# A change to a kernel

A Trainium2 kernel in raw Bass. Each change is traced through the code before it is run; then its result is given, and at the end why.

## The inputs

From the reference program:

~~~python
D_MODEL = 1024
BATCH = 1
SEQ = 1024
DEPTH = 1
MEM_LEN = 256
MLA_HEADS = 8
MLA_NOPE = 64
MLA_ROPE = 32
MLA_V = 64
MLA_Q_RANK = 256
MLA_KV_RANK = 128
FOX_HEADS = 8
FOX_HEAD_DIM = 64
MIX_WIDTH = MLA_HEADS * MLA_V + FOX_HEADS * FOX_HEAD_DIM
IN_COLS = MLA_Q_RANK + MLA_KV_RANK + MLA_ROPE + 3 * FOX_HEADS * FOX_HEAD_DIM + FOX_HEADS
X_HEADS = 4
X_HEAD_DIM = D_MODEL // X_HEADS
N_EXPERTS = 32
TOP_K = 4
D_EXPERT = D_MODEL
SWIGLU_LIMIT = 7.0
SWIGLU_ALPHA = 1.702
ROPE_THETA = 10000.0
Q_BLOCK = 128
EPS = 1e-6
kernel_name = "hymba_mla_fox_memxattn_moe"
_drawn_inputs = setup_inputs
def setup_inputs(seed: int = 0) -> dict:
    key = jax.random.key(seed)
    ks = jax.random.split(key, 32)
    f32 = jnp.float32
    L = DEPTH
    nrm = lambda k, shape, fan_in: jax.random.normal(k, shape, f32) * (fan_in ** -0.5)
    gain = lambda k, shape: 1.0 + 0.02 * jax.random.normal(k, shape, f32)
    small = lambda k, shape: 0.01 * jax.random.normal(k, shape, f32)
    return {
        "x": jax.random.normal(ks[0], (BATCH, SEQ, D_MODEL), f32),
        "mem": jax.random.normal(ks[1], (BATCH, MEM_LEN, D_MODEL), f32),
        "ln_mix": gain(ks[2], (L, D_MODEL)),
        "w_in": nrm(ks[3], (L, D_MODEL, IN_COLS), D_MODEL),
        "q_norm": gain(ks[4], (L, MLA_Q_RANK)),
        "w_q_up": nrm(ks[5], (L, MLA_Q_RANK, MLA_HEADS * (MLA_NOPE + MLA_ROPE)), MLA_Q_RANK),
        "kv_norm": gain(ks[6], (L, MLA_KV_RANK)),
        "w_kv_up": nrm(ks[7], (L, MLA_KV_RANK, MLA_HEADS * (MLA_NOPE + MLA_V)), MLA_KV_RANK),
        "b_forget": jax.random.uniform(ks[8], (L, FOX_HEADS), f32, minval=1.0, maxval=4.0),
        "g_out_mla": gain(ks[9], (L, MLA_HEADS * MLA_V)),
        "g_out_fox": gain(ks[10], (L, FOX_HEADS * FOX_HEAD_DIM)),
        "w_o": nrm(ks[11], (L, MIX_WIDTH, D_MODEL), MIX_WIDTH),
        "ln_cross": gain(ks[12], (L, D_MODEL)),
        "mem_norm": gain(ks[13], (L, D_MODEL)),
        "w_xq": nrm(ks[14], (L, D_MODEL, D_MODEL), D_MODEL),
        "w_mem_kv": nrm(ks[15], (L, D_MODEL, 2 * D_MODEL), D_MODEL),
        "w_xo": nrm(ks[16], (L, D_MODEL, D_MODEL), D_MODEL),
        "ln_ffn": gain(ks[17], (L, D_MODEL)),
        "w_router": nrm(ks[18], (L, D_MODEL, N_EXPERTS), D_MODEL),
        "b_router": small(ks[19], (L, N_EXPERTS)),
        "w_gate_up": nrm(ks[20], (L, N_EXPERTS, D_MODEL, 2 * D_EXPERT), D_MODEL),
        "b_gate_up": small(ks[21], (L, N_EXPERTS, 2 * D_EXPERT)),
        "w_down": nrm(ks[22], (L, N_EXPERTS, D_EXPERT, D_MODEL), D_EXPERT),
        "b_down": small(ks[23], (L, N_EXPERTS, D_MODEL)),
        "ln_final": gain(ks[24], (D_MODEL,)),
    }
def setup_inputs(seed=0):
    import zlib
    import numpy as np
    out = dict(_drawn_inputs(seed))
    spreads = {}
    factors = {'ln_cross': 5.987,
     'mem_norm': 4.406,
     'b_gate_up': 39.974,
     'b_down': 45.84,
     'ln_final': 8.115,
     'ln_ffn': 5.517,
     'b_router': 6.986}
    for name, (base, spread) in spreads.items():
        noise = np.random.default_rng([zlib.crc32(name.encode()), seed]).standard_normal(out[name].shape)
        drawn = base * np.exp(spread * noise) if base else spread * noise
        out[name] = __import__('jax').numpy.asarray(drawn.astype(out[name].dtype))
    for name, factor in factors.items():
        out[name] = (out[name] * factor).astype(out[name].dtype)
    return out
~~~

## The kernel

This version passes the check below. Parts that the changes do not touch are left out, as marked.

~~~python
from contextlib import ExitStack
import concourse.bass as bass
import numpy as np
from concourse import mybir
F32 = mybir.dt.float32
BF16 = mybir.dt.bfloat16
I32 = mybir.dt.int32
U32 = mybir.dt.uint32
ALU = mybir.AluOpType
ACT = mybir.ActivationFunctionType
AX = mybir.AxisListType.X
P = 128
EPS = 1e-6
MASKED = -1e30
class Handoff:
    def __init__(self, sem, name):
        self.full = sem(name + "_full")
        self.free = sem(name + "_free")
        self.base = 0
    def after(self, fills):
        later = object.__new__(Handoff)
        later.full, later.free, later.base = self.full, self.free, self.base + fills
# ... lines 23 to 26 left out
    S.T, S.D = x.shape[1:]
    S.NT, S.KD = S.T // P, S.D // P
    S.M = mem.shape[1]
    S.MT = S.M // P
    S.QR, S.KR, S.RO = 256, 128, 32
    S.H, S.DN, S.DV = 8, 64, 64
    S.DQ = S.DN + S.RO
    S.FW = S.H * S.DV
    S.LAT = S.QR + S.KR + S.RO + S.H
    S.IN = S.LAT + 3 * S.FW
    S.XH, S.XD = 4, S.D // 4
    S.E = w_router.shape[-1]
    S.TOP = 4
    S.CAP = 256
    S.MORE = S.T * S.TOP // (S.CAP + 1)
    S.ITEMS = S.E + S.MORE
    S.CLASSES = 6
    return S
def build(nc, S, a, out):
    T, D, NT, KD, H, FW, E, CAP = S.T, S.D, S.NT, S.KD, S.H, S.FW, S.E, S.CAP
    ctx = ExitStack()
    with ctx:
        def sem(name):
            return ctx.enter_context(nc.semaphore(name))
        base = (nc.sbuf_base + 63) // 64 * 64
# ... lines 52 to 60 left out
        keep = Region(0, 15)
        const = keep("const", [P, S.NCONST])
        ident, tri, mask = const[:, 0:P], const[:, P:2 * P], const[:, 2 * P:3 * P]
# ... lines 64 to 67 left out
        before_b = keep("before_b", [P, P], BF16)
        ones_b = keep("ones_b", [P, P], BF16)
        ones = keep("ones", [P, P])
        gains = keep("gains", [P, 4 * KD + 3 + KD])
        g_mix, g_cross, g_mem, g_ffn = (gains[:, k * KD:(k + 1) * KD] for k in range(4))
        g_lat, g_out = gains[:, 4 * KD:4 * KD + 3], gains[:, 4 * KD + 3:]
        bf_row = keep("bf_row", [P, H])
        br_row = keep("br_row", [P, E])
        key = keep("key", [P, NT, E])
        mv = keep("mv", [P, NT, 2], BF16)
# ... lines 78 to 85 stand in the diff
        spent_at = keep.at
        w_r_at = keep.at
        w_r = keep("w_r", [P, KD, E])
        ident_x, mask_x = (nc.alloc_sbuf_tensor_at(n, [P, P], BF16, offset=w_r_at + 2 * P * k)
                           for k, n in enumerate(("ident_x", "mask_x")))
        rn_t_at = keep.at
        rn_t = keep("rn_t", [P, KD, P])
        spent_end = keep.at
        lg = keep("lg", [P, NT, E])
        xscale = keep("xscale", [P, NT])
        cnt = keep("cnt", [P, E])
        bounds = keep("bounds", [P, S.CLASSES], I32)
        keep.at, keep_at = spent_at, keep.at
# ... lines 99 to 103 left out
        keep.at = keep_at
        h_res = Region(15, 47)("h_res", [P, NT, D])
# ... lines 106 to 204 left out
        part = r("part", [P, NT, E])
# ... lines 206 to 215 left out
        SLOTS = 6
        slots = [Region(95 + 16 * c, 111 + 16 * c)(f"slot{c}", [P, KD, 512]) for c in range(SLOTS)]
        r = Region(63, 95)
        act_t = r("act_t", [P, KD, CAP])
        y_t = r("y_t", [P, KD, CAP])
# ... lines 221 to 228 left out
        b_dn = r("b_dn", [P, E * KD])
        glu = [r(f"glu{b}", [P, CAP]) for b in range(2)]
        lin = [r(f"lin{b}", [P, CAP]) for b in range(2)]
        sig = [r(f"sig{b}", [P, CAP]) for b in range(2)]
# ... lines 233 to 236 left out
        sidx = r("sidx", [P, 4], I32)
        share = r("share", [P, 2])
        ov = r("ov", [P, 8, NQ])
# ... lines 240 to 250 stand in the diff
        def scratch(name, shape, dt=F32):
            return nc.dram_tensor(name, shape, dt, kind="Internal").ap()
        d_q = scratch("d_q", [H, S.DQ, T])
# ... lines 254 to 260 left out
        d_sum = scratch("d_sum", [T, D])
        d_gate = scratch("d_gate", [T * E, 1])
        bank = [ctx.enter_context(nc.psum_tensor(f"bank{b}", [P, 512], F32)) for b in range(4)]
        wide = [ctx.enter_context(nc.psum_tensor(f"wide{b}", [P, 1024], F32)) for b in range(2)]
# ... lines 265 to 269 left out
        pp2 = [wide[0][:, 0:512], wide[0][:, 512:1024]]
# ... lines 271 to 296 left out
        def b_groups():
            used, at_, plan, rows_ = [0, 0], 0, [], []
# ... lines 299 to 355 left out
        a_ss, a_rstd, a_lss, a_lrstd = sem("a_ss"), sem("a_rstd"), sem("a_lss"), sem("a_lrstd")
        a_xt, a_latn, a_latt = sem("a_xt"), sem("a_latn"), sem("a_latt")
        a_pu = [Handoff(sem, f"a_pu{b}") for b in range(2)]
        a_pc = Handoff(sem, "a_pc")
        a_fz, a_fl, a_logf = sem("a_fz"), sem("a_fl"), sem("a_logf")
        a_up, a_qk = sem("a_up"), sem("a_qk")
# ... lines 362 to 371 left out
        b_v, b_gain = sem("b_v"), sem("b_gain")
# ... lines 373 to 393 left out
        x_hnt, x_qx, x_h = sem("x_hnt"), sem("x_qx"), sem("x_h")
# ... lines 395 to 402 left out
        def x_use(kinds, kind, i):
# ... lines 404 to 407 left out
            first, second = (places.index((kind, u)) + 1 for u in (t, t + 1))
# ... lines 409 to 420 left out
        def further_blocks(eng, body, at_first, at_last, some=None):
            some = any_further(eng) if some is None else some
            with eng.If(some > 0):
                at_first()
                with eng.Fori(E, S.ITEMS) as i:
                    active = eng.value_load(items[0:1, 2, bass.ds(i, 1)], min_val=0, max_val=1)
                    with eng.If(active > 0):
                        body(i)
                barrier(eng, 5)
                at_last()
# ... lines 431 to 437 stand in the diff
        r_st = sem("r_st")
        r_rank = sem("r_rank")
# ... lines 440 to 444 left out
        e_left = sem("e_left")
        e_sidx, e_share = sem("e_sidx"), sem("e_share")
# ... lines 447 to 452 stand in the diff
        assert F_TILES[-1][1] == NT
        def apart(eng):
            eng.sem_inc(passed, 1)
# ... lines 456 to 459 left out
        def _(sp):
# ... lines 461 to 492 left out
            def store_qk(i):
# ... lines 494 to 499 left out
                sp.dma_start(d_k[:, S.DN:, now].rearrange("h d t -> d h t"),
                             st_kr[:, :].unsqueeze(1).to_broadcast([S.RO, H, P])).then_inc(a_st[KR_].free, 16)
# ... lines 502 to 536 left out
            def mix_store(h, hd, last=False):
                s = hd % 2
                sp.wait_ge(mix_full, mix_full_done + S.XH * h + hd + 1)
                sp.dma_start(d_vw[hd * S.M:(hd + 1) * S.M, bass.ds(h * MIX, MIX)].rearrange("(u m) n -> m u n", u=S.MT),
                             mix_out[last][s][:, :, :]).then_inc(mix_free[s], 16)
# ... lines 542 to 593 left out
                sp.dma_start(d_xn[t * P:(t + 1) * P, :], rn[:, t, :]).then_inc(r_st, 16)
            for t in range(NT):
                if t >= 2:
# ... lines 597 to 606 stand in the diff
            def expert_of(i):
                return sp.value_load(items[0:1, 0, bass.ds(i, 1)], min_val=0, max_val=E - 1)
            sp.wait_ge(r_st, 16 * NT)
            sp.wait_ge(r_chosen, LISTED)
            first = expert_of(0)
            load(slots[0][:, :, :], expert_part(0, first), e_w[0].full)
            sp.wait_ge(e_xg, 32)
# ... lines 614 to 622 stand in the diff
                    load(slots[c][:, :, :], expert_part(c, e), e_w[c].full)
            def sp_item(i):
                refill(i, expert_of(i))
            with sp.Fori(1, E) as i:
                sp_item(i)
            def rows_for_norm():
                for t in range(NT):
                    load(h_out[:, t, :], d_sum[t * P:(t + 1) * P, :], f_in[t])
            def normed_rows(first):
                for t in range(NT):
                    sp.wait_ge(f_o, first + t + 1)
# ... lines 634 to 644 left out
        def _(po):
# ... lines 646 to 659 left out
            po.tensor_copy(ident_b[:, :], ident).then_inc(init, 1)
# ... lines 661 to 664 left out
            po.tensor_tensor(before_b[:, :], tri, ident, ALU.subtract).then_inc(init, 1)
            po.wait_ge(a_ss, 1)
            power(mem_ss[:, 5:6], mem_ss[:, 4:5], D, 1).then_inc(a_rstd, 1)
            barrier(po, 1)
            def a_latent(i):
                po.wait_ge(a_lss, i + 1)
                apart(po)
                power(st_a[:, 6:7], st_a[:, 2:3], S.QR, 1)
                power(st_a[:, 7:8], st_a[:, 3:4], S.KR, 1).then_inc(a_lrstd, 1)
            def a_pre(i):
                po.wait_ge(a_ss, i + 1)
# ... lines 676 to 678 left out
                po.tensor_copy(rstd_a[:, bass.ds(i, 1)], st_a[:, 4:5]).then_inc(a_rstd, 1)
# ... lines 680 to 684 left out
            po.sem_inc(b_all.free, 1)
# ... lines 686 to 714 left out
            gain(W_O_FIRST, KD).then_inc(b_gain, 1)
# ... lines 716 to 723 left out
            po.sem_inc(x_row.free, 1)
# ... lines 725 to 735 left out
            def r_rows(i):
                po.wait_ge(x_h, i + 1)
# ... lines 738 to 763 left out
                        out=xg[:, hb, :], out_offset=None, in_=d_xn,
                        in_offset=bass.IndirectOffsetOnAxis(ap=gidx[:, hb:hb + 1], axis=0),
                        bounds_check=T - 1, oob_is_err=False).then_inc(e_xg, 16)
# ... lines 767 to 787 stand in the diff
                for hb in range(2):
                    po.indirect_dma_start(
                        out=share[:, hb:hb + 1], out_offset=None, in_=d_gate,
                        in_offset=bass.IndirectOffsetOnAxis(ap=sidx[:, 2 + hb:3 + hb], axis=0),
                        bounds_check=T * E - 1, oob_is_err=False).then_inc(e_share, 16)
            def scatter(i):
                po.wait_ge(e_y.full, i + 1)
                apart(po)
                for hb in range(2):
                    po.indirect_dma_start(
                        out=d_sum, out_offset=bass.IndirectOffsetOnAxis(ap=sidx[:, hb:hb + 1], axis=0),
                        in_=y_sb[:, hb, :], in_offset=None,
                        bounds_check=T - 1, oob_is_err=False, compute_op=ALU.add).then_inc(e_y.free, 16)
                po.wait_ge(e_y.free, 32 * (i + 1))
                po.sem_inc(e_left, 1)
            po.sem_inc(e_left, 1)
            gather(1)
            po.wait_ge(s_st, 16 * (NT + 1))
# ... lines 806 to 815 left out
            def norm_factors(first):
                for n, (t0, t1) in enumerate(F_TILES):
                    po.wait_ge(f_mean, f_mean_done + first + n + 1)
# ... lines 819 to 832 left out
            def put_last_rows():
# ... lines 834 to 838 left out
                po.sem_inc(e_left, 1)
# ... lines 840 to 846 left out
        def _(ac):
# ... lines 848 to 851 left out
            for t in range(S.MT):
                ac.wait_ge(m_rs, t + 1)
                ac.activation(mem_n[:, t, :], mem_sb[:, t, :], ACT.Copy, scale=mem_ss[:, 2 + t:3 + t]).then_inc(m_n, 1)
            ac.wait_ge(a_x.full, 16)
            ac.activation(wide[1][:, :], x_sb[:, :], ACT.Square, accum_out=mem_ss[:, 4:5])
            ac.drain().then_inc(a_ss, 1)
            ac.wait_ge(a_rstd, 1)
            ac.activation(x_sb[:, :], x_sb[:, :], ACT.Copy, scale=mem_ss[:, 5:6])
            ac.drain().then_inc(a_scaled, 1)
            ac.sem_inc(a_x.free, 1)
            barrier(ac, 1)
            for g in range(7):
                ac.sem_inc(a_st[g].free, A_STORES[g])
            for hd in (a_pc, *a_pu, *b_in, b_cneg, *b_s):
                ac.sem_inc(hd.free, 1)
            def a_pre(i):
                ac.wait_ge(a_x.full, 16 * (i + 1))
                ac.activation(sq_a[:, :], x_sb[:, :], ACT.Square, accum_out=st_a[:, 0:1])
                ac.drain().then_inc(a_ss, 1)
                ac.sem_inc(a_x.free, 1)
            def x_scaled(i):
                ac.wait_ge(a_rstd, i + 1)
# ... lines 874 to 876 left out
            def turned_out(gs, i):
                for g in gs:
# ... lines 879 to 881 left out
                    ac.activation(st_q[g][:, :, :], pt[b][0:top, :].rearrange("p (h t) -> p h t", h=4),
                                  ACT.Copy).then_inc(a_pt[b].free, 1)
                    ac.drain().then_inc(a_st[g].full, 1)
            def a_main(i, more):
                ac.wait_ge(a_fz, i + 1)
# ... lines 887 to 889 left out
                ac.drain().then_inc(a_lss, 1)
                ac.activation(fz[:, 2, :], fz[:, 1, :], ACT.Exp)
                ac.drain()
                ac.activation(fz[:, 3, :], fz[:, 2, :], ACT.Ln, bias=1.0).then_inc(a_fl, 1)
# ... lines 894 to 906 left out
                for g in range(2):
                    ac.wait_ge(a_pu[g].full, 2 * i + 1)
                    ac.activation(q_sb[:, hq * g:hq * (g + 1), :],
                                  bank_u(g)[:, 0:hq * S.DQ].rearrange("p (h c) -> p h c", h=hq),
                                  ACT.Copy, scale=-SCALE[0]).then_inc(a_pu[g].free, 1)
                ac.drain().then_inc(a_up, 1)
                ac.wait_ge(a_pu[0].full, 2 * i + 2)
                ac.wait_ge(a_st[KN].free, a_st_free(KN, i))
                ac.activation(st_kn.rearrange("p c t -> p (c t)"), bank_u(0), ACT.Copy).then_inc(a_pu[0].free, 1)
# ... lines 916 to 923 left out
                ac.activation(v_fox[:, bass.ds(i, 1), :].rearrange("p o c -> p (o c)"), pp[1][:, :],
                              ACT.Copy).then_inc(a_pp[1].free, 1)
# ... lines 926 to 943 left out
            def b_second(h, p, a_):
                y, i = B_PAIRS[p]
                if i >= 4:
                    b, k = B_PLAN[p][a_][1]
                    ac.wait_ge(b_pt[b].full, b_pt[b].base + B_PT[b] * h + k)
                    ac.activation(prob_t[0][a_][:, 4:i + 1, :].rearrange("p k t -> p (k t)"), pt[b][:, 0:(i - 3) * P],
                                  ACT.Copy).then_inc(b_pt[b].free, 1)
                    ac.drain().then_inc(b_pta, 1)
            def b_out(h, p):
# ... lines 953 to 955 left out
                ac.activation(o_t[:, bass.ds(h + y * HP, 1), i * P:(i + 1) * P].rearrange("p o t -> p (o t)"), pp[b][:, 0:P],
                              ACT.Copy).then_inc(b_po[b].free, 1)
# ... lines 958 to 980 left out
            for s in range(2):
                ac.sem_inc(mix_free[s], 16)
# ... lines 983 to 985 left out
            for hd in c_w:
                ac.sem_inc(hd.free, 1)
# ... lines 988 to 993 left out
            for hd in (x_s, *x_w):
                ac.sem_inc(hd.free, 1)
            def x_square(i):
                ac.wait_ge(x_h, i + 1)
# ... lines 998 to 1008 left out
            def x_queries(i):
                for g in range(2):
                    ac.wait_ge(x_pp[g].full, x_pp_use(g, i))
                    ac.activation(qx_t[:, 4 * g:4 * g + 4, :].rearrange("p k t -> p (k t)"), pp[g][:, :],
                                  ACT.Copy).then_inc(x_pp[g].free, 1)
                ac.drain().then_inc(x_qx, 1)
            def x_body(i, before, more=True):
                ac.wait_ge(x_nm, i + 1)
                apart(ac)
                for hh in range(S.XH):
                    e = ac.activation(px[:, hh, :], wide[0][:, hh * S.M:(hh + 1) * S.M], ACT.Exp,
                                      bias=st_x[:, 8 + hh:9 + hh], scale=xscale[:, bass.ds(i, 1)],
# ... lines 1021 to 1027 left out
                if before is not None:
                    r_rows(before)
# ... lines 1030 to 1034 left out
            x_body(NT - 1, NT - 2, False)
            x_square(NT - 1)
            r_rows(NT - 1)
# ... lines 1038 to 1058 stand in the diff
                for g in range(4):
                    b, k = g % 2, g // 2 + 1
                    ac.wait_ge(e_rows[b].full, rows_use(b, i, k, more_shares > 0))
                    hb, half_d = g // 2, g % 2
                    ac.activation(y_sb[:, hb, half_d * 512:(half_d + 1) * 512], wide[1][:, b * 512:(b + 1) * 512],
                                  ACT.Copy, scale=share[:, hb:hb + 1]).then_inc(e_rows[b].free, 1)
                ac.drain().then_inc(e_y.full, 1)
            def nothing_back():
                for b in range(2):
                    ac.wait_ge(e_rows[b].full, rows_use(b, -1, 2))
                    ac.sem_inc(e_rows[b].free, 1)
            def squares(tiles, use):
                for t in tiles:
# ... lines 1072 to 1078 stand in the diff
                    if m == 1 and before is not None:
                        rows_back(before)
                    if m == 1 and first:
                        nothing_back()
                    if last and m >= 6:
                        squares(((0, 1), (2, 3, 4, 5, 6, 7))[m - 6], 2)
                for m in range(KD):
                    b, k = (m // 2) % 2, m // 4 + 1
                    if m % 2 == 0:
                        ac.wait_ge(e_dn[b].full, 2 * i + k)
                    if last:
                        if m % 2 == 1:
                            ac.sem_inc(e_dn[b].free, 1)
# ... lines 1092 to 1118 stand in the diff
        def _(pe):
            def transposes(dst, srcs, idn):
                for j, s in enumerate(srcs):
                    m = pe.transpose(dst[0:s.shape[-1], j * P:j * P + s.shape[0]], s, idn)
                return m
            def product(dst, parts, n=None):
                n = n or len(parts)
                for k, (l, r_) in enumerate(parts):
# ... lines 1127 to 1132 left out
            for t in range(S.MT):
                pe.wait_ge(m_n, t + 1)
                for g in range(KD // 4):
                    b = n % 2
                    pe.wait_ge(m_pt[b].free, n // 2 + 1)
                    transposes(pt[b], [mem_n[:, t, (4 * g + j) * P:(4 * g + j + 1) * P] for j in range(4)],
                               ident).then_inc(m_pt[b].full, 1)
# ... lines 1140 to 1162 left out
            def turn(use, b, srcs):
                pe.wait_ge(a_pt[b].free, use)
                return transposes(pt[b], srcs, ident).then_inc(a_pt[b].full, 1)
# ... lines 1166 to 1182 left out
            def turn_queries(i):
                pe.wait_ge(a_qk, i + 1)
                for g in (Q0, Q1):
                    turn(a_st_use(g, i), A_ST[g][0], [q_sb[:, 4 * g + j, :] for j in range(4)])
            def a_tile(i, more):
                pe.wait_ge(a_xt, i + 1)
# ... lines 1189 to 1193 left out
                pe.wait_ge(a_latt, i + 1)
# ... lines 1195 to 1210 left out
                pe.wait_ge(a_logf, i + 1)
# ... lines 1212 to 1256 left out
            def turned(h, p, a_):
                i = B_PAIRS[p][1]
                pe.wait_ge(b_p[a_], NP * h + p + 1)
                for g, (b, k) in enumerate(B_PLAN[p][a_]):
                    pe.wait_ge(b_pt[b].free, b_pt[b].base + B_PT[b] * h + k)
                    transposes(pt[b], [prob[a_][:, j * P:(j + 1) * P] for j in range(4 * g, min(4 * g + 4, i + 1))],
                               ident).then_inc(b_pt[b].full, 1)
            def turned_sums(h, y):
# ... lines 1265 to 1267 left out
                transposes(pt[b], [rr[:, y * NP:(y + 1) * NP]], ident).then_inc(b_pt[b].full, 1)
# ... lines 1269 to 1334 left out
            def x_turn(i, kind):
                last = kind == "R" and isinstance(i, int) and i == NT - 1
# ... lines 1337 to 1369 left out
            def x_logits(i):
                pe.wait_ge(r_rnt, i + 1)
                pe.wait_ge(x_w[0].free, x_w_use(0, "L", i))
                product(wide[1][:, 0:E], [(rn_t[:, k, :], w_r[:, k, :]) for k in range(KD)]).then_inc(x_w[0].full, 1)
# ... lines 1374 to 1382 left out
            def x_body(i, before, done, ahead=2):
# ... lines 1384 to 1397 left out
                for g in range(2):
                    pe.wait_ge(x_pt[g].free, x_pt_use(g, "P", i))
                    transposes(pt[g], [px[:, c // S.MT, (c % S.MT) * P:(c % S.MT + 1) * P]
                                       for c in range(4 * g, 4 * g + 4)], ident).then_inc(x_pt[g].full, 1)
# ... lines 1402 to 1457 left out
            def rows_free(b, i, k, beyond=False):
                pe.wait_ge(e_rows[b].free, rows_use(b, i, k, beyond))
            def e_turn_out(i, groups=range(4), beyond=False):
                pe.wait_ge(e_yt, i + 2)
                for g in groups:
# ... lines 1463 to 1465 left out
                    transposes(wide[1][:, b * 512:(b + 1) * 512],
                               [y_t[:, 4 * hd + j, hb * P:(hb + 1) * P] for j in range(4)], ident)\
                        .then_inc(e_rows[b].full, 1)
            def no_second_rows():
                for b in range(2):
                    pe.sem_inc(e_rows[b].full, 1)
# ... lines 1472 to 1482 left out
            def down(i, m, w, k0=0, k1=KD, first=False):
# ... lines 1484 to 1490 left out
                if m % 2 == 1:
                    x.then_inc(e_dn[b].full, 1)
            def e_down_first(i, w):
                pe.wait_ge(e_w[4].full, 16 * (i + 1))
                for m in (0, 2):
                    pe.wait_ge(e_dn[m // 2].free, 2 * i + 1)
# ... lines 1497 to 1499 left out
            def e_down(i, ms, w):
                for m in ms:
                    if m == 4:
                        pe.wait_ge(e_w[5].full, 16 * (i + 1))
                    if m >= 4 and m % 2 == 0:
                        pe.wait_ge(e_dn[m // 2 % 2].free, 2 * i + 2)
                    down(i, m, w)
            def e_rows_down(i, turn_in):
                for hd in range(2):
                    pe.wait_ge(e_w[4 + hd].full, 16 * (i + 1))
                    rows_free(hd, i, 1)
# ... lines 1511 to 1526 stand in the diff
                return pe.value_load(items[0:1, 1, bass.ds(i, 1)], min_val=0, max_val=CAP)
            def whole(i, before, w, n_before, later, look_ahead=None):
# ... lines 1529 to 1531 left out
                if before is not None:
                    if_second(n_before, lambda: e_turn_out(before, (0, 1)), nothing)
                e_gate_up(i, 2, 3, w)
                if before is not None:
# ... lines 1536 to 1555 left out
            for c in range(S.CLASSES - 1):
                if c == 3:
                    e_index(0)
                below.append(pe.value_load(bounds[0:1, c:c + 1], min_val=0, max_val=E))
            below.append(E)
            pe.wait_ge(r_ex, 3)
# ... lines 1562 to 1570 stand in the diff
            assert E <= 2 ** LEVELS
            def item(w):
                i, n, n_before = pe.snap(at), pe.snap(held), pe.snap(held_before)
                later = pe.snap(held_later)
                def look_ahead():
                    pe.reg_mov(held_before, n)
                    pe.reg_mov(held, later)
# ... lines 1578 to 1583 stand in the diff
                with pe.Fori(0, 2):
                    with pe.If_lt(at, end):
                        if level == 1:
# ... lines 1587 to 1589 left out
            for c, w in enumerate(reversed(WIDTHS)):
                up_to(below[c], w, LEVELS)
            assert S.T * S.TOP <= E * P
# ... lines 1593 to 1597 left out
        def _(ve):
# ... lines 1599 to 1601 left out
            for hd in (*m_pt, *m_pp):
                ve.sem_inc(hd.free, 1)
# ... lines 1604 to 1629 left out
            def x_copies_a(i):
# ... lines 1631 to 1634 left out
                ve.drain().then_inc(a_xt, 1)
                ve.sem_inc(a_x.free, 1)
            def a_tile(i, more):
# ... lines 1638 to 1645 left out
                ve.drain().then_inc(a_fz, 1)
# ... lines 1647 to 1650 left out
                c1, s1 = ci.rearrange("p o c -> p (o c)"), si.rearrange("p o c -> p (o c)")
# ... lines 1652 to 1656 left out
                ve.wait_ge(a_lrstd, i + 1)
# ... lines 1658 to 1661 left out
                ve.wait_ge(a_fl, i + 1)
# ... lines 1663 to 1665 left out
                ve.drain().then_inc(a_logf, 1)
                ve.wait_ge(a_pt[0].full, a_pt[0].base + A_PT[0] * i + 2)
                scaled(lat_t[:, :, :], pt[0][:, 0:3 * P], g_lat, 3, P)
                ve.drain().then_inc(a_latt, 1)
# ... lines 1670 to 1672 left out
                ve.wait_ge(a_up, i + 1)
# ... lines 1674 to 1679 left out
                ve.drain().then_inc(a_qk, 1)
# ... lines 1681 to 1694 left out
            def row_low(h, p, a_):
# ... lines 1696 to 1699 left out
                if y == 0:
                    ve.tensor_reduce(low[:, n:n + 1], wide[a_][:, 0:L], AX, ALU.min)
                    ve.drain().then_inc(b_low, 1)
                    if p == NT - 1 and a_ == 1:
                        ve.sem_inc(b_in[0].free, 1)
                else:
# ... lines 1706 to 1712 left out
                    if p == NP - 1 and a_ == 1:
                        ve.sem_inc(b_in[1].free, 1)
                        ve.sem_inc(b_cneg.free, 1)
# ... lines 1716 to 1772 left out
            for n, (t, y) in enumerate(C_ITEMS):
# ... lines 1774 to 1777 left out
                for g in range(2):
                    src, hd, use = c_place(n, g)
                    at_ = h_res[:, t, g * 512:(g + 1) * 512]
# ... lines 1781 to 1787 left out
            def x_residual(i):
# ... lines 1789 to 1793 left out
                ve.drain().then_inc(x_h, 1)
            def r_copies(i):
# ... lines 1796 to 1800 left out
                if not (isinstance(i, int) and i == NT - 1):
                    ve.sem_inc(x_row.free, 1)
            def r_logits(i):
# ... lines 1804 to 1806 left out
                ve.scalar_tensor_tensor(out=lg_now[:, :], in0=wide[1][:, 0:E], scalar=rstd[:, bass.ds(RN + i, 1)],
                                        in1=br_row[:, :], op0=ALU.mult, op1=ALU.add).then_inc(x_w[0].free, 1)
# ... lines 1809 to 1877 left out
            ve.sem_inc(r_chosen, 1)
# ... lines 1879 to 1904 left out
            def expert_at(i):
                return ve.value_load(items[0:1, 0, bass.ds(i, 1)], min_val=0, max_val=E - 1)
# ... lines 1907 to 1932 left out
            first = expert_at(0)
            hots(0, first)
            indices(0, first)
            ve.tensor_copy(ixp[:, :], ixs[:, :])
            ve.wait_ge(r_ex, 2)
            ve.tensor_tensor(part[:, :, :], part[:, :, :], sel[:, :, :], ALU.mult)
            ve.drain()
            ve.tensor_reduce(part_sum[:, :], part[:, :, :], AX, ALU.add)
            ve.drain()
            ve.reciprocal(part_sum[:, :], part_sum[:, :])
# ... lines 1943 to 1949 stand in the diff
                for m in range(KD):
                    b = m % 2
                    ve.wait_ge(e_gu[b].full, e_gu[b].base + 4 * i + m // 2 + 1)
                    ve.tensor_scalar(glu[b][:, :], pp[b][:, 0:CAP], b_gu[:, bass.ds(e * 2 * KD + 2 * m, 1)], 7.0,
                                     ALU.add, ALU.min).then_inc(e_glu, 1)
                    ve.tensor_scalar(lin[b][:, :], pp[b][:, CAP:2 * CAP], b_gu[:, bass.ds(e * 2 * KD + 2 * m + 1, 1)],
                                     7.0, ALU.add, ALU.min).then_inc(e_gu[b].free, 1)
                    if m % 2 == 1:
                        ve.sem_inc(e_w[m // 2].free, 1)
                    ve.drain()
                    ve.tensor_scalar(lin[b][:, :], lin[b][:, :], -7.0, 1.0, ALU.max, ALU.add)
                    ve.drain()
                    ve.tensor_tensor(lin[b][:, :], lin[b][:, :], glu[b][:, :], ALU.mult)
                    ve.drain()
                    ve.wait_ge(e_sig, KD * i + m + 1)
# ... lines 1965 to 1973 stand in the diff
                        ve.drain().then_inc(e_sidx, 1)
                        ve.tensor_copy(ixp[:, :], ixs[:, :])
                        if last:
                            means(0, NT)
                ve.drain()
                if last:
                    x_copies(i + 1, (0, 1))
                else:
                    x_copies(i + 1)
                    hots(i + 2, nxt)
# ... lines 1984 to 1988 left out
            ve.wait_ge(ld["bias"], 32)
# ... lines 1990 to 2041 left out
            def norm(first, squared, between=None):
                for n, (t0, t1) in enumerate(F_TILES):
                    for t in range(t0, t1):
# ... lines 2045 to 2048 left out
                        ve.wait_ge(f_rstd, first + n + 1)
                        if between is not None:
                            between(t)
                        normed(h_out[:, t, :], h_out[:, t, :], rstd_f[:, t:t + 1])
            def completed(b):
                if b == 0:
                    ve.wait_ge(e_share, 32 * E + 16)
                ve.wait_ge(e_rows[b].full, rows_use(b, E - 1, 1))
                cut = last_rows[:, b * 512:(b + 1) * 512]
                ve.scalar_tensor_tensor(out=cut, in0=wide[1][:, b * 512:(b + 1) * 512], scalar=share[:, 0:1], in1=cut,
                                        op0=ALU.mult, op1=ALU.add).then_inc(e_rows[b].free, 1)
            def at_tile(t):
                if t == 3:
                    completed(0)
                elif t == NT - 1:
                    ve.wait_ge(r_ss, 2 * NT + 1)
                    ve.tensor_scalar(rstd_l[:, 0:1], sum_l[:, 0:1], 1.0 / D, EPS, ALU.mult, ALU.add)
# ... lines 2066 to 2077 left out
def kernel(**inputs):
# ... lines 2079 to 2083 left out
    S = shapes(v["x"], v["mem"], v["w_q_up"], v["w_router"], v["w_in"])
    C = _np.ascontiguousarray
# ... lines 2086 to 2088 left out
    const = [_np.eye(P), at[:, None] <= at[None, :], _np.where(at[:, None] < at[None, :], MASKED, 0.0),
             _np.tile(_np.arange(S.CAP), (P, 1)), at[:, None]]
    const = C(_np.concatenate([c.astype(_np.float32) for c in const], axis=1))
    S.NCONST = const.shape[1]
# ... lines 2093 to 2096 left out
    E, KD, D = S.E, S.KD, S.D
# ... lines 2098 to 2119 left out
~~~

## The check

Each version is built for the chip and then run in the instruction-level simulator with its race detector on. The run must end, and the outputs must be finite and agree with the reference within bounds. A version can fail by a data race, a semaphore race, a deadlock, NaN or inf, wrong values, a read of memory that it has not written, or a refusal by the build. The simulator fills memory that was never written with NaN and refuses most reads of bytes that still belong to an earlier tile.

## Change 1, to the kernel above

~~~diff
--- before.py
+++ after.py
@@ -78,8 +78,8 @@
         shift = keep("shift", [P, S.ITEMS + 2])
         items = keep("items", [P, 3, S.ITEMS + 2], I32)
         half = keep("half", [P, 16])
-        BP = 3 * S.E
-        b_rows = keep("b_rows", [BP, S.D], BF16)
+        TG = P // S.E
+        gates_t = keep("gates_t", [P, S.NT // TG, P])
         sums = keep("sums", [P, 32])
         rstd = keep("rstd", [P, 32])
         CN, XN, RN = 0, 16, 24
@@ -240,11 +240,10 @@
         h_out = Region(15, 47)("h_out", [P, NT, D])
         last_rows = Region(59, 63)("last_rows", [P, D])
         g_fin = r("g_fin", [P, D])
-        expert_b = r("expert_b", [BP, E], BF16)
-        this_b = r("this_b", [BP, P], BF16)
-        b_fp = nc.alloc_sbuf_tensor_at("b_fp", [BP, D], F32, offset=base + 71 * 1024)
-        b_mid = nc.alloc_sbuf_tensor_at("b_mid", [BP, D], BF16, offset=base + 75 * 1024)
-        b_thrice = nc.alloc_sbuf_tensor_at("b_thrice", [P, KD, BP], F32, offset=base + 75 * 1024)
+        b_rows = nc.alloc_sbuf_tensor_at("b_rows", [P, D], F32, offset=base + 71 * 1024)
+        b_often = nc.alloc_sbuf_tensor_at("b_often", [P, KD, P], F32, offset=base + 75 * 1024)
+        staged = [nc.alloc_sbuf_tensor_at(f"staged{n}", [P, 2, 512], F32, offset=base + at_ * 1024)
+                  for n, at_ in enumerate((79, 83, 59))]
         sum_f = r("sum_f", [P, NT])
         rstd_f = r("rstd_f", [P, NT])
         sum_l, rstd_l = r("sum_l", [P, 2]), r("rstd_l", [P, 2])
@@ -431,7 +430,12 @@
         def nothing():
             pass
         e_rows = [x_w[b].after((2 - b) * NT) for b in range(2)]
-        BIAS_ROWS = 2
+        BIAS_ROUNDS = [(u, n) for u in range(NT // TG) for n in range(2)]
+        bias_done = [(a_xt, NT), (a_latt, NT), (a_up, NT), (a_qk, NT)]
+        gates_turned, gates_in = (a_fz, NT), (a_lss, NT)
+        bias_taken = {"ve": (a_fl, NT), "ac": (a_logf, NT)}
+        bias_staged, bias_late, bias_rest = (a_lrstd, NT), (a_ss, NT), (a_rstd, NT)
+        assert TG == 4 and len(BIAS_ROUNDS) == 4
         r_ss, r_rstd, r_rnt, r_chosen, r_ex, r_rn = (
             sem("r_ss"), sem("r_rstd"), sem("r_rnt"), sem("r_chosen"), sem("r_ex"), sem("r_rn"))
         SELECTED, PLACED, LISTED = 1, 2, 3
@@ -447,6 +451,8 @@
         s_st, r_gate = sem("s_st"), sem("r_gate")
         e_dn = [Handoff(sem, f"e_dn{b}") for b in range(2)]
         e_xt, e_glu, e_sig, e_act, e_yt = sem("e_xt"), sem("e_glu"), sem("e_sig"), sem("e_act"), sem("e_yt")
+        def bias_bank(j):
+            return (pp2[j] if j < 2 else wide[1][:, (j - 2) * 512:(j - 1) * 512])[:, :]
         f_rstd, f_o, f_out = sem("f_rstd"), sem("f_o"), sem("f_out")
         f_mean, f_mean_done = a_latn, NT
         F_TILES = [(0, 2), (2, 6), (6, 8)]
@@ -597,10 +603,9 @@
                     store_rows(t - 2)
                 if t == NT - 1:
                     store_rows(NT - 2)
-                sp.wait_ge(x_h, t + 1)
                 if t == NT - 1:
+                    sp.wait_ge(x_h, t + 1)
                     store_rows(NT - 1)
-                sp.dma_start(d_sum[t * P:(t + 1) * P, :], h_res[:, t, :]).then_inc(s_st, 16)
             load(b_gu[:, :], a["b_gu"], ld["bias"])
             load(b_dn[:, :], a["b_dn"], ld["bias"])
             load(g_fin[:, :], a["ln_final"].partition_broadcast(P), ld["g_fin"])
@@ -614,9 +619,14 @@
             sp.wait_ge(r_gate, 1)
             sp.dma_start(d_gate.rearrange("(t p e) o -> p t (e o)", p=P, e=E), part[:, :, :]).then_inc(s_st, 16)
             load(slots[1][:, :, :], expert_part(1, first), e_w[1].full)
-            sp.wait_ge(s_st, 16 * (NT + 1))
+            sp.wait_ge(s_st, 16)
+            sp.wait_ge(gates_turned[0], gates_turned[1] + 1)
             for c in range(2, SLOTS):
                 load(slots[c][:, :, :], expert_part(c, first), e_w[c].full)
+            sp.wait_ge(bias_late[0], bias_late[1] + 3)
+            sp.wait_ge(bias_rest[0], bias_rest[1] + 1)
+            for t in range(NT):
+                sp.dma_start(d_sum[t * P:(t + 1) * P, :], h_res[:, t, :]).then_inc(s_st, 16)
             def refill(i, e):
                 for c in range(SLOTS):
                     sp.wait_ge(e_w[c].free, i)
@@ -767,21 +777,14 @@
             po.wait_ge(r_st, 16 * NT)
             po.wait_ge(r_ex, 1)
             gather(0)
-            po.wait_ge(r_ex, 4)
-            po.tensor_copy(b_rows[:, :], b_fp[:, :])
-            po.tensor_tensor(expert_b[:, :], const[0:BP, 0:E], const[0:BP, E:2 * E], ALU.add)
-            po.drain()
-            po.tensor_tensor(b_fp[:, :], b_fp[:, :], b_rows[:, :], ALU.subtract)
-            po.tensor_tensor(expert_b[:, :], expert_b[:, :], const[0:BP, 2 * E:3 * E], ALU.add)
-            po.drain()
-            po.tensor_copy(b_mid[:, :], b_fp[:, :])
-            po.drain()
-            po.tensor_copy(b_rows[E:2 * E, :], b_mid[E:2 * E, :])
-            po.drain()
-            po.tensor_tensor(b_fp[:, :], b_fp[:, :], b_mid[:, :], ALU.subtract)
-            po.drain()
-            po.tensor_copy(b_rows[2 * E:3 * E, :], b_fp[2 * E:3 * E, :])
-            po.drain().then_inc(b_gain, 1)
+            def late_bias(n):
+                u, c = BIAS_ROUNDS[n]
+                at_ = h_res[:, TG * u + 2:TG * u + 4, c * 512:(c + 1) * 512]
+                po.wait_ge(bias_staged[0], bias_staged[1] + n + 1)
+                po.tensor_tensor(at_, at_, staged[n][:, :, :], ALU.add)
+                po.drain().then_inc(bias_late[0], 1)
+            for n in range(3):
+                late_bias(n)
             def shares(i):
                 po.wait_ge(e_sidx, i + 1)
                 apart(po)
@@ -1038,21 +1041,28 @@
             for hb in range(2):
                 ac.activation(xg[:, hb, :], pcol.to_broadcast([P, D]), ACT.Copy, scale=0.0)
             ac.drain().then_inc(r_ex, 1)
-            for hd in e_dn:
-                ac.sem_inc(hd.free, 1)
             ac.sem_inc(e_yt, 1)
             ac.wait_ge(r_chosen, SELECTED)
             ac.activation(part[:, :, :], lg[:, :, :], ACT.Exp)
             ac.drain().then_inc(r_ex, 1)
             ac.wait_ge(ld["bias"], 32)
-            for g in range(3):
-                ac.activation(b_thrice[:, :, g * E:(g + 1) * E], b_dn.rearrange("p (e m) -> p m e", m=KD), ACT.Copy)
+            for g in range(TG):
+                ac.activation(b_often[:, :, g * E:(g + 1) * E], b_dn.rearrange("p (e m) -> p m e", m=KD), ACT.Copy)
             ac.drain().then_inc(r_ex, 1)
             for b in range(2):
                 ac.wait_ge(e_rows[b].full, e_rows[b].base + 1)
-                ac.activation(b_fp[:, b * 512:(b + 1) * 512], wide[1][0:BP, b * 512:(b + 1) * 512], ACT.Copy)\
+                ac.activation(b_rows[:, b * 512:(b + 1) * 512], wide[1][:, b * 512:(b + 1) * 512], ACT.Copy)\
                     .then_inc(e_rows[b].free, 1)
             ac.drain().then_inc(r_ex, 1)
+            ac.wait_ge(gates_turned[0], gates_turned[1] + 1)
+            ac.activation(gates_t.rearrange("p u t -> p (u t)"), wide[0][:, 0:NT // TG * P], ACT.Copy)
+            ac.drain().then_inc(gates_in[0], 1)
+            for n in range(3):
+                for j in range(2, TG):
+                    done, before = bias_done[j]
+                    ac.wait_ge(done, before + n + 1)
+                    ac.activation(staged[n][:, j - 2, :], bias_bank(j), ACT.Copy).then_inc(bias_taken["ac"][0], 1)
+                ac.drain().then_inc(bias_staged[0], 1)
             def rows_back(i, more_shares=0):
                 ac.wait_ge(e_left, i + 1)
                 ac.wait_ge(e_share, 32 * (i + 1) + more_shares)
@@ -1072,7 +1082,7 @@
                     ac.wait_ge(f_in[t], 16 * use)
                     ac.activation(y_sb[:, 1, :], h_out[:, t, :], ACT.Square, accum_out=sum_f[:, t:t + 1])
                     ac.drain().then_inc(r_ss, 1)
-            def step(i, e, before, first=False, last=False):
+            def step(i, before, first=False, last=False):
                 for m in range(KD):
                     ac.wait_ge(e_glu, KD * i + m + 1)
                     ac.activation(sig[m % 2][:, :], glu[m % 2][:, :], ACT.Sigmoid, scale=1.702).then_inc(e_sig, 1)
@@ -1092,27 +1102,24 @@
                         if m % 4 == 3:
                             ac.sem_inc(e_w[4 + m // 4].free, 1)
                         continue
-                    x = ac.activation(y_t[:, m, :], pp2[b][:, (m % 2) * CAP:(m % 2 + 1) * CAP], ACT.Identity,
-                                      bias=b_dn[:, bass.ds(e * KD + m, 1)])
+                    x = ac.activation(y_t[:, m, :], pp2[b][:, (m % 2) * CAP:(m % 2 + 1) * CAP], ACT.Copy)
                     if m % 2 == 1:
                         x.then_inc(e_dn[b].free, 1)
                     if m % 4 == 3:
                         ac.sem_inc(e_w[4 + m // 4].free, 1)
                 ac.drain().then_inc(e_yt, 1)
-            def expert_at(i):
-                return ac.value_load(items[0:1, 0, bass.ds(i, 1)], min_val=0, max_val=E - 1)
             ac.wait_ge(r_chosen, LISTED)
-            step(0, expert_at(0), None, True)
+            step(0, None, True)
             with ac.Fori(1, E - 1) as i:
-                step(i, expert_at(i), i - 1)
-            step(E - 1, expert_at(E - 1), E - 2, last=True)
+                step(i, i - 1)
+            step(E - 1, E - 2, last=True)
             for b in range(2):
                 ac.wait_ge(e_rows[b].free, rows_use(b, E - 1, 1) + 1)
                 ac.activation(y_sb[:, 1, b * 512:(b + 1) * 512], last_rows[:, b * 512:(b + 1) * 512], ACT.Square,
                               accum_out=sum_l[:, b:b + 1])
                 ac.drain().then_inc(r_ss, 1)
             def ac_further(i):
-                step(i, expert_at(i), None)
+                step(i, None)
                 rows_back(i, 16)
             further_blocks(ac, ac_further, lambda: ac.sem_inc(e_y.full, 1), lambda: squares(range(NT), 3))
         @block.tensor
@@ -1511,16 +1518,18 @@
                     for k in range(KD):
                         if hd == 0:
                             pe.wait_ge(e_act, KD * i + k + 1)
+                        if hd == 1 and k == KD - 1:
+                            break
                         x = pe.matmul(wide[1][:, hd * 512:(hd + 1) * 512], act_t[:, k, 0:P], slots[4 + hd][:, k, :],
-                                      start=k == 0, stop=False)
-                        if hd == 1 and k in (0, 1, KD - 1):
-                            x.then_inc(e_dn[k % (KD - 1)].full, 1)
-                    if hd == 0:
-                        pe.wait_ge(b_gain, BIAS_ROWS)
-                    for c0, c1, s in (((0, 512, e_rows[0].full),),
-                                      ((512, 768, e_dn[1].full), (768, 1024, e_rows[1].full)))[hd]:
-                        pe.matmul(wide[1][:, c0:c1], this_b[:, :], b_rows[:, c0:c1], start=False, stop=c1 % 512 == 0)\
-                            .then_inc(s, 1)
+                                      start=k == 0, stop=hd == 0 and k == KD - 1)
+                        if hd == 1 and k in (0, 1, KD - 2):
+                            x.then_inc(e_dn[k % (KD - 2)].full, 1)
+                        if hd == 0 and k == KD - 1:
+                            x.then_inc(e_rows[0].full, 1)
+                    if hd == 1:
+                        for c0, s in ((0, e_dn[1].full), (256, e_rows[1].full)):
+                            pe.matmul(wide[1][:, 512 + c0:768 + c0], act_t[:, KD - 1, 0:P], slots[5][:, KD - 1, c0:c0 + 256],
+                                      start=False, stop=c0 > 0).then_inc(s, 1)
                     if hd == 0:
                         turn_in()
             def rows_in(i):
@@ -1562,9 +1571,25 @@
             for b in range(2):
                 pe.wait_ge(e_rows[b].free, e_rows[b].base + 1)
                 for m in range(4 * b, 4 * b + 4):
-                    x = pe.transpose(wide[1][0:BP, m * P:(m + 1) * P],
-                                     b_thrice[:, m, :], ident)
+                    x = pe.transpose(wide[1][:, m * P:(m + 1) * P],
+                                     b_often[:, m, :], ident)
                 x.then_inc(e_rows[b].full, 1)
+            pe.wait_ge(r_gate, 1)
+            transposes(wide[0], [part[:, TG * u:TG * (u + 1), :].rearrange("p t e -> p (t e)") for u in range(NT // TG)],
+                       ident).then_inc(gates_turned[0], 1)
+            def bias_round(n):
+                u, c = BIAS_ROUNDS[n]
+                for j in range(TG):
+                    if n > 0:
+                        taken, before = bias_taken["ve" if j < 2 else "ac"]
+                        pe.wait_ge(taken, before + 2 * (n - 1) + j % 2 + 1)
+                    at_ = slice(j * E, (j + 1) * E)
+                    pe.matmul(bias_bank(j), gates_t[at_, u, :], b_rows[at_, c * 512:(c + 1) * 512], start=True, stop=True)\
+                        .then_inc(bias_done[j][0], 1)
+            pe.wait_ge(gates_in[0], gates_in[1] + 1)
+            pe.wait_ge(r_ex, 4)
+            for n in range(3):
+                bias_round(n)
             at = pe.alloc_register("item_at")
             pe.reg_mov(at, 0)
             LEVELS = 5
@@ -1578,6 +1603,7 @@
                     pe.reg_mov(held_later, rows_in(i + 2))
                 with pe.If_lt(at, 1):
                     e_turn_in(0, range(4))
+                    bias_round(3)
                 whole(i, i - 1, w, n_before, later, look_ahead)
                 pe.reg_mov(at, i + 1)
             def up_to(end, w, level):
@@ -1943,7 +1969,20 @@
             ve.drain()
             ve.tensor_tensor(part[:, :, :], part[:, :, :], part_sum[:, :].unsqueeze(2).to_broadcast([P, NT, E]), ALU.mult)
             ve.drain().then_inc(r_gate, 1)
+            def bias_added(n, js):
+                u, c = BIAS_ROUNDS[n]
+                for j in js:
+                    done, before = bias_done[j]
+                    at_ = h_res[:, TG * u + j, c * 512:(c + 1) * 512]
+                    ve.wait_ge(done, before + n + 1)
+                    ve.tensor_tensor(at_, at_, bias_bank(j), ALU.add).then_inc(bias_taken["ve"][0], 1)
+            for n in range(3):
+                bias_added(n, range(2))
             x_copies(0)
+            bias_added(3, range(TG))
+            ve.drain().then_inc(bias_rest[0], 1)
+            for hd in e_dn:
+                ve.sem_inc(hd.free, 1)
             hots(1, expert_at(1))
             def step(i, e, last=False):
                 follow, nxt = expert_at(i + 1), None if last else expert_at(i + 2)
@@ -1965,9 +2004,6 @@
                     ve.tensor_tensor(act_t[:, m, :], lin[b][:, :], sig[b][:, :], ALU.mult).then_inc(e_act, 1)
                     if m == 1:
                         indices(i + 1, follow)
-                    if m == 5:
-                        ve.wait_ge(b_gain, BIAS_ROWS)
-                        ve.tensor_copy(this_b[:, :], expert_b[:, bass.ds(e, 1)].to_broadcast([BP, P]))
                     if m == 6:
                         ve.wait_ge(e_left, i + 1)
                         ve.tensor_copy(sidx[:, :], ixp[:, :])
~~~

### Trace

1. The diff, in order.
 - `keep`: `b_rows` (96 x 1024 bf16) becomes `gates_t` [P,2,P] fp32.
 - The 71 KiB area gets fp32 `b_rows` and `b_often`. `staged[0..2]` go at 79, 83 and 59 KiB. `expert_b` and `this_b` go.
 - Eleven semaphores of the `a_` family are reused from base NT.
 - SP: the `d_sum` stores move later, one `x_h` wait stays, and slots 2-5 wait on `gates_turned`.
 - Pool: the bf16 bias split becomes three `late_bias` adds.
 - ACT: four copies of `b_dn`, a gate copy, staging, and plain Copy for `y_t`.
 - PE: the bias matmuls leave `e_rows_down`; gate transposes and four `bias_round`s arrive.
 - VE: `bias_added`, and the first `e_dn.free` increments.

2. Space. `gates_t` takes 2*128*4 = 1024 bytes where `b_rows` took 2048, so `keep` shrinks. `b_rows` covers 71-75 KiB and `b_often` 8*128*4 = 4096 bytes, 75-79. Both lie over `y_t` (71-79, after `act_t` at 63-71). Each `staged` is 4096 bytes: 79-83, 83-87, 59-63. The last is `last_rows`, used only at the end.

3. Is the arithmetic right? `b_often[p,m,32g+e]` is `b_dn[p,e*8+m]`. Its transposes put on row 32g+e the bias of expert e, columns m*128+p. The gate transpose of `part[:,4u:4u+4,:]` puts gate (t=j, e) on row 32j+e. The product of rows 32j..32j+31 gives tokens by 512 columns for tile 4u+j. The rounds are (0,0), (0,1), (1,0), (1,1). VE adds j=0,1 in rounds 0-2 and j=0..3 in round 3; Pool adds tiles 4u+2 and 4u+3 in rounds 0-2. Each of the 16 tile-halves gets one addition. `part` is masked by `sel` and normalised before `r_gate`, so the sum is the gated bias. Removing the bias from every `y_t` and from `e_rows_down` matches it.

4. Are the operands legal? K=32 starts at partition 0, 32, 64 or 96 for both inputs, and M=128. The Trainium skill's TensorE page gives those four as row tile starts. Its PSUM page forbids different row tiles in one bank. Here j=0,1 use the halves of `wide[0]` and j=2,3 those of `wide[1]`: one 2 KiB bank per row tile, the same in every round. Pool reads `staged` and `h_res`, both SBUF.

5. Bank reuse. The gate transposes write `wide[0][:,0:256]`; ACT copies them, drains and raises `gates_in`, and round 0 waits for it. `wide[1]` held the bias transposes; ACT's fourth `r_ex` follows their copies, and round 0 waits `r_ex` 4. Counting: xg zero 1, Exp 2, `b_often` 3, `b_rows` 4. Round 1 waits taken NT+1 and NT+2, round 2 NT+3 and NT+4, round 3 NT+5 and NT+6. VE and ACT each give two per round, in j order, so three rounds supply six. Each wait covers the previous reader of that bank.

6. Do the reused semaphores stand at NT? `a_xt`, `a_latt`, `a_up`, `a_qk`, `a_fz`, `a_lss`, `a_fl`, `a_logf` and `a_lrstd` get one increment per tile. `a_ss` has a prelude increment, and `a_pre` waits `a_ss, i + 1` for later tiles: 1+7 = 8. `a_rstd` likewise: `x_scaled` waits i+1 after the prelude used 1. Whether an omitted alias such as the one behind `mix_full` takes one of them is not printed.

7. Can round 3 deadlock? PE runs rounds 0-2, then at item 0 `e_turn_in(0)` and `bias_round(3)`. VE runs adds 0-2, `x_copies(0)`, then add 3. Pool issues `gather(0)` before `late_bias`, so the turn-in has its data. ACT stages rounds 0-2 without waiting on Pool. SP has already issued slots 0-5 when it waits for `bias_late` NT+3 and `bias_rest` NT+1. Pool's `s_st` wait of 16*9 comes after its late adds and `gather(1)`. No cycle appears.

8. Does PE overwrite round 3 before VE reads it? `wide[0]` is next written under `e_dn[b].free`, whose first increment is now VE's, after a drain. `wide[1]` is next written by turn-outs. The `e_rows` free count could be met by ACT's earlier copies, so the question is real. `e_gate_up(i, 2, 3, w)` stands before the later turn-out and needs VE to release its `pp` bank in `step(0)`, after the round-3 drain. The earlier turn-out depends on `n_before`; its initial register value is left out.

9. Overlays. `b_rows` under `y_t`: ACT writes `y_t` only after `e_dn.full` from item 0, and PE matmuls complete in program order, after round 3's reads. `staged[0]` and `staged[1]` at 79-87 meet a buffer in omitted lines. Were it `y_sb`, its first write waits `e_left` and `e_share`, both behind Pool's late adds. The printed lines do not show it to be `xg` or the transposed input.

10. `d_sum`. SP stores `h_res` after both completion waits. VE's `bias_rest` follows a drain, and Pool's increments follow drains. ACT's reads of `h_res` in `r_rows` precede `r_ex` 2, which VE waits for. The removed per-tile `x_h` waits served these stores; the wait at t=7 stays before the `b_gu` load. `s_st` counts: `d_gate` first makes 16, where SP waits, then eight stores make 144.

11. `part` and the slots. SP waits for both its DMA of `part` (`s_st` 16) and the PE transposes before loading slots 2-5. Slot 1 is loaded before the transpose wait, and was already loaded there while the `part` DMA was still reading, so that DMA's source likely lies elsewhere. `gates_turned` is raised by the last transpose, which completes last.

12. `e_rows_down`. KD-2 = 6: k=0 raises `e_dn[0]`, k=1 `e_dn[1]`, k=6 `e_dn[0]`, the first half of k=7 `e_dn[1]`, the second half `e_rows[1]`. ACT's last step waits for two each, which match. Could `e_w[5].free` come early? ACT raises it after the first half while PE still reads `slots[5][:,7,256:512]`. A refill for the last step's count belongs only to further blocks, which need an expert above 256 rows against a mean of 128; with these draws that is unlikely. The column groups accumulate over all eight k.

13. Weighing. No certain fault was found. For the last step, the early release in step 12 needs an overflow block. The riskiest new access is the reuse of `wide[0]` and `wide[1]` by round 3; `e_dn.free` moved to VE closes the first and the `e_gu` chain the second. What remains open is the hidden layout under `staged` and the hidden semaphore aliases. The forecast is that it passes.

Verdict before the run: it passes the check (chance of passing: 73 in 100).

### Result

The version failed with a data race.

~~~text
RaceCondition: Single-core race (core 0)
WRITE(slot5_186) without proper synchronization with prior op READ(slot5_186) which is PE instruction #7112, but this WRITE is only synchronized with PE instructions through #7111. The current op is SDMA packets on HWDGE queue of SP (qSPDynamicHW) engines 0,1,2,3,4,5,6,7,8,9,10,11,12,13,14,15 (#287 on engine 0).
Prior Instruction I-8702 :  PE Matmult out=[dt.float32@wide1_set+768:[[1024, 128], [1, 256]]] in=[dt.float32@slot5_186_set+3840:[[4096, 128], [1, 256]], dt.float32@act_t_187_set+1792:[[2048, 128], [1, 128]]] start_tensor_calc=False stop_tensor_calc=True tile_size=(128, 128) tile_position=(0, 0)  update:S[x_w1_full]++1
Current Instruction I-668 :  SP DMACopy out=[dt.float32@slot5_186_set:[[4096, 128], [1, 4096]], R64[SP_bcreg0_lo:SP_bcreg0_hi]] in=[dt.float32@in_w_dn_set:R[SP_tmp_666][[4096, 128], [1, 4096]], R64[SP_bcreg0_lo:SP_bcreg0_hi]] queue=qSPDynamicHW mode=Copy oob_is_err=True cce_op=AluOpType.bypass single_packet=False ant_dge_precooked=True  update:S[e_w5_full]+=16
~~~

## Trying a fix

Step 12 found this early release. PE #7112, prior I-8702, reads `slots[5]` for `wide1` from column 768 and raises `x_w1_full`; the last `e_dn[1].full` and `e_w[5].free` cover only #7111. Current I-668 is SP's slot-5 refill, so ACT must also wait for `e_rows[1].full`.

~~~diff
--- before.py
+++ after.py
@@ -1100,4 +1100,6 @@
                         if m % 2 == 1:
                             ac.sem_inc(e_dn[b].free, 1)
+                        if m == KD - 1:
+                            ac.wait_ge(e_rows[1].full, rows_use(1, E - 1, 1))
                         if m % 4 == 3:
                             ac.sem_inc(e_w[4 + m // 4].free, 1)
~~~

In its last step ACT releases slot 5 only after the final half-bank matmul, using the count with which VE's `completed(1)` waits for it. PE needs nothing more from ACT between the already awaited first half and that matmul, so no cycle appears. Slot 4 is safe: its release follows a matmul of the second bank. The remaining risk is a fault in the further blocks or the final norm that this race hid. Chance of passing: 87 in 100.

The patched version failed with a data race.

~~~text
RaceCondition: Single-core race (core 0)
WRITE(slot5_186) without proper synchronization with prior op READ(slot5_186) which is PE instruction #7112, but this WRITE is only synchronized with PE instructions through #7111. The current op is SDMA packets on HWDGE queue of SP (qSPDynamicHW) engines 0,1,2,3,4,5,6,7,8,9,10,11,12,13,14,15 (#287 on engine 0).
Prior Instruction I-8703 :  PE Matmult out=[dt.float32@wide1_set+768:[[1024, 128], [1, 256]]] in=[dt.float32@slot5_186_set+3840:[[4096, 128], [1, 256]], dt.float32@act_t_187_set+1792:[[2048, 128], [1, 128]]] start_tensor_calc=False stop_tensor_calc=True tile_size=(128, 128) tile_position=(0, 0)  update:S[x_w1_full]++1
[cut]
~~~

### A second try, on top of the first

The first try named the right read but its patch fell short: the same fault remains. SP's write of slot 5 is still ordered only through PE #7111, and the prior read is #7112 (now I-8703), the half from `wide1` column 768. So ACT's added wait on `e_rows[1].full`, which stands only under `if last:`, did not carry #7112 to `e_w[5].free`. What reaches SP likely comes from the second `e_dn[1].full`, which change 1 puts on the first half, one matmul before the last read of `slots[5]`. The old code raised it from a bias matmul after every such read. A repair can restore that order at the source: finish k=7, raise `e_rows[1].full`, then raise `e_dn[1].full` from a PE drain. A bare `sem_inc` would not show completion. ACT's extra wait goes.

~~~diff
--- before.py
+++ after.py
@@ -1100,6 +1100,4 @@
                         if m % 2 == 1:
                             ac.sem_inc(e_dn[b].free, 1)
-                        if m == KD - 1:
-                            ac.wait_ge(e_rows[1].full, rows_use(1, E - 1, 1))
                         if m % 4 == 3:
                             ac.sem_inc(e_w[4 + m // 4].free, 1)
@@ -1530,7 +1528,7 @@
                             x.then_inc(e_rows[0].full, 1)
                     if hd == 1:
-                        for c0, s in ((0, e_dn[1].full), (256, e_rows[1].full)):
-                            pe.matmul(wide[1][:, 512 + c0:768 + c0], act_t[:, KD - 1, 0:P], slots[5][:, KD - 1, c0:c0 + 256],
-                                      start=False, stop=c0 > 0).then_inc(s, 1)
+                        pe.matmul(wide[1][:, 512:1024], act_t[:, KD - 1, 0:P], slots[5][:, KD - 1, :],
+                                  start=False, stop=True).then_inc(e_rows[1].full, 1)
+                        pe.drain().then_inc(e_dn[1].full, 1)
                     if hd == 0:
                         turn_in()
~~~

The drain follows every read of slot 5, and the path through `e_dn[1].full` to `e_w[5].free` carries its increment as it carried #7111. Counts stand: `e_dn[1]` still gets two for the item and `e_rows[1]` one. The drain waits on no other engine, so it closes no cycle. What remains is how the checker credits a PE drain, and any fault in the further blocks that this race hid. Chance of passing: 76 in 100.

The patched version passed the check.

The pass confirms that a PE drain behind the last `slots[5]` read, raising the second `e_dn[1].full`, orders the refill; the patched version was not run on a chip. It cures the fault, giving up the early signal between the halves. The first try's "ACT must also wait" is false: no ACT wait was needed. Its claim that ACT "releases slot 5 only after" the final matmul holds only for the last step, under `if last:`; the other steps release slot 5 without that wait.

## Why change 1 failed

An input buffer may be given back only on a completion that comes after its last read. The TensorE page says matmuls complete in program order, so a signal from one matmul covers the reads before it and not those of the next. Before the change the last `e_dn[1].full` came from a matmul that read `this_b` and `b_rows`, behind all the `slots[5]` products, so ACT's release at m = 7 needed no wait of its own.

On a chip nothing orders the pair either. The second matmul is short, while the DMA page gives about 0.6 µs to first byte, so damage is unlikely but not excluded (not run).

The trace in hindsight. Step 12 reached the place and stated that PE "still reads `slots[5][:,7,256:512]`" when ACT raises `e_w[5].free`. It then dismissed the refill because further blocks "need an expert above 256 rows against a mean of 128". The mean 1024*4/32 = 128 says nothing of the largest load, which was never computed. The ordering fault needed no such estimate: SP's ordinary `Fori(1, E)` refills the slots too, and `refill` waits only on `e_w[c].free`. The message does not name the item of the refill; an ordinary one, behind an item before the last, is likely, since the wait under `if last:` changed nothing. If so, the run does not show whether the guess "with these draws that is unlikely" was false.

Step 13 ranked that release below the reuse of `wide[0]` and `wide[1]`, which no message touches and which the patched version keeps. Step 11 closed the load of `slots[1]` by what the old version did. The DMA to `d_gate` reads the whole of `part`; if `part` lies outside `slots[1]`, that covers PE's transposes too, and the patched version passes with this load still before the transpose wait.

To carry over. When a matmul is split and its halves raise different semaphores, check that the release of an input buffer is ordered after a signal raised by the last matmul reading that buffer, or by a later matmul or a drain after it. Do not excuse an early release by guessing that the data-dependent refill never runs.
